# A change to a kernel

A Trainium2 kernel in raw Bass. Each change is traced through the code before it is run; then its result is given, and at the end why.

## The inputs

From the reference program:

~~~python
D_MODEL = 1024
BATCH = 1
SEQ = 128
DEPTH = 2
DEC_BATCH = 1
DEC_SEQ = 512
PAST_LEN = 128
GRID_W = 64
N_BRANCH = 4
BR_W = 512
H_A = 4
DK_A = 128
DV_A = 128
CHUNK = 64
CONV_K = 3
HY_BANDS = 16
HY_EMB = 1 + 2 * HY_BANDS
HY_FF = 64
H_C = 4
DH_C = 128
WIN_R = 8
WIN_C = 16
H_D = 4
DQK_D = 64
DV_D = 128
Q_BLOCK = 128
ROPE_BASE = 10000.0
EPS = 1e-6
N_A = 4 * BR_W + 4 * H_A
N_B = 4 * BR_W
N_C = 4 * BR_W
N_D = 4 * BR_W
N_IN = N_A + N_B + N_C + N_D
kernel_name = 'hybrid_prefix_diffusion_trunk_step'
~~~

The reference program's inputs, by name, type and shape:

~~~text
x_prompt: float32 [1, 128, 1024]
x_sample: float32 [1, 512, 1024]
state_gdn: float32 [1, 2, 2, 4, 128, 128]
cache_nat_kv: float32 [1, 2, 2, 4, 128, 128]
cache_diff_kv: float32 [1, 2, 2, 4, 128, 128]
c: float32 [1, 1024]
c_ctx: float32 [1024]
w_mod: float32 [2, 1024, 3072]
b_mod: float32 [2, 3072]
g_pre: float32 [2, 1024]
g_post: float32 [2, 1024]
w_in: float32 [2, 1024, 8208]
gdn_conv: float32 [2, 3, 1536]
gdn_a_log: float32 [2, 2, 4]
gdn_dt_bias: float32 [2, 2, 4]
gdn_norm: float32 [2, 128]
hy_conv: float32 [2, 3, 1536]
hy_w1: float32 [2, 33, 64]
hy_b1: float32 [2, 64]
hy_w2: float32 [2, 64, 64]
hy_b2: float32 [2, 64]
hy_w3: float32 [2, 64, 1024]
hy_b3: float32 [2, 1024]
hy_decay: float32 [2, 1024]
hy_skip: float32 [2, 2, 512]
nat_rpb: float32 [2, 4, 15, 31]
diff_lam: float32 [2, 4, 64]
diff_norm: float32 [2, 128]
w_branch: float32 [2, 4, 512, 1024]
w_merge: float32 [2, 1024, 4096]
b_merge: float32 [2, 4096]
w_out: float32 [2, 1024, 1024]
~~~

## The kernel

This version passes the check below. Parts that the changes do not touch are left out, as marked.

~~~python
import concourse.bass as bass
from concourse import mybir
from contextlib import ExitStack
import math
import numpy as np
DEPTH, D, NT, SAMPLE, PROMPT = 2, 1024, 640, 512, 128
HALF = NT // 2
TILES, KT, HEADS, W = 5, 8, 4, 128
GRID_W, WIN_R, WIN_C = 64, 8, 16
BANDS, HY_EMB, HY_FF = 16, 33, 64
EPS = 1e-6
LEVELS = 7
SP1 = NT + 1
CONV_TILE = [0, 128, 256, 384, 513]
BIAS_W = 14 * GRID_W
RING, SPLITS = 2, 2
MOD_RING = 4
UNIT, MERGE_BLOCKS = 4, 12
MOD_BLOCKS, BRANCH_BLOCKS, OUT_BLOCKS = 24, HEADS * UNIT + MERGE_BLOCKS, 8
BRANCH_PROJ = HEADS * UNIT + 8
SPLIT_BLOCKS = 4 * BRANCH_BLOCKS + OUT_BLOCKS
# ... lines 22 to 26 left out
def program(nc, I, O):
    f32, f32r, u8 = mybir.dt.float32, mybir.dt.float32r, mybir.dt.uint8
    ALU, ACT, AX = mybir.AluOpType, mybir.ActivationFunctionType, mybir.AxisListType
    ctx = ExitStack()
    with ctx:
        def sb(name, shape, dt=f32):
            return ctx.enter_context(nc.sbuf_tensor(name, [shape[0], int(np.prod(shape[1:]))], dt))
# ... lines 34 to 40 left out
        h_hi_v, h_lo_v = view(h_hi, KT, NT), view(h_lo, KT, NT)
# ... lines 42 to 49 left out
        tmp640 = sb("tmp640", [128, NT])
# ... lines 51 to 55 left out
        swap = sb("swap", [128, 128])
        dist = sb("dist", [128, TILES])
        neg_half = sb("neg_half", [128, 16])
# ... lines 59 to 68 left out
        lam_s = sb("lam_s", [128, 8])
# ... lines 70 to 78 left out
        stat = sb("stat", [128, 64])
        AREA = 16800
        area = sb("area", [128, AREA])
        class Area:
            def __init__(self, at=0):
                self.at = at
            def take(self, *dims):
                n = int(np.prod(dims))
                v = view(area, *dims, at=self.at)
                self.at += n
                assert self.at <= AREA, self.at
                return v
        psum_a = [ctx.enter_context(nc.psum_tensor(f"proj{i}", [128, 1024], f32)) for i in range(2)]
        M = ctx.enter_context(nc.psum_tensor("mix", [128, 2048], f32))
# ... lines 93 to 100 left out
            def at(self, layer, n):
                return layer * (self.per * self.step) + n * self.step + self.first
        def held(eng):
            eng.sem_inc(passed[eng.engine.name], 1)
        def per_unit(name, k=1, step=1, first=0):
            return Signal(name, HEADS * k, step=step, first=first)
        raw_in = [Signal(f"raw_in{s}", MOD_BLOCKS // MOD_RING + (SPLIT_BLOCKS // RING if s < RING else 0), step=16)
                  for s in range(MOD_RING)]
        hi_ready = Signal("weight_hi_ready", SPLIT_BLOCKS, first=RING)
        lo_ready = Signal("weight_lo_ready", SPLIT_BLOCKS, first=RING)
        block_done = Signal("block_done", SPLIT_BLOCKS, first=SPLITS)
        proj_taken = Signal("proj_taken", 4 * BRANCH_PROJ + OUT_BLOCKS, first=2)
# ... lines 113 to 117 left out
        rope_in = [Signal(f"rope_in{i}", 1, step=16) for i in range(2)]
# ... lines 119 to 152 left out
        A_s_out, A_stored = per_unit("A_s_out", step=16), per_unit("A_stored")
        A_o, A_ot, A_y = per_unit("A_o"), per_unit("A_ot"), per_unit("A_y")
        B_const = [Signal(f"B_const{i}", 1, step=16) for i in range(4)]
        B_conv = per_unit("B_conv", 3)
        B_win, B_filt_mm, B_filt = per_unit("B_win"), per_unit("B_filt_mm"), per_unit("B_filt")
        B_h_mm, B_h = per_unit("B_h_mm"), per_unit("B_h")
        B_tr, B_vt, B_u, B_y0, B_inv = (per_unit(n, 2) for n in ("B_tr", "B_vt", "B_u", "B_yf", "B_inv"))
        B_z1, B_y = per_unit("B_z1"), per_unit("B_y")
        def attention(n, dma, once, each):
            return {**{k: per_unit(f"{n}_{k}", step=16) for k in dma}, **{k: per_unit(f"{n}_{k}") for k in once},
# ... lines 163 to 171 stand in the diff
        gate_diag, gate_mm, gate_bc = Signal("gate_diag", 1), Signal("gate_mm", 1), Signal("gate_bc", 1)
        y_sq, y_rn, x_new = Signal("y_sq", 1), Signal("y_rn", 1), Signal("x_new", 1)
        x_back = Signal("x_back", 1, step=16)
        x_reload = Signal("x_reload", 1, step=16)
        x_out = Signal("x_out", 0, step=16)
        pre = Area()
        x_tm = pre.take(TILES, D)
        x_n_v = pre.take(TILES, D)
# ... lines 180 to 183 left out
        end = Area(TILES * D)
# ... lines 185 to 199 left out
        X = a.take(2, TILES, 128)
# ... lines 201 to 203 left out
        S = a.take(2, 128)
# ... lines 205 to 219 left out
        bo = Area(B_over)
        vt_b, Yf, z1 = bo.take(TILES, 128), bo.take(8, 128), bo.take(NT)
        t1, t2 = view(tmp640, 4, 128), view(gate_sg_t, 4, 128)
        c_ = Area()
        qT, kT, vT, gT = c_.take(NT), c_.take(NT), c_.take(NT), c_.take(NT)
        v_t = c_.take(TILES, 128)
        k_p = c_.take(128)
        ctx_k, ctx_v = c_.take(128), c_.take(128)
        bias = c_.take(BIAS_W)
# ... lines 229 to 238 stand in the diff
            return v.rearrange("p (b c) -> p b c", b=2)
        def raw_uses(n):
            return n // RING + (MOD_BLOCKS // MOD_RING + 1)
        def base(b):
# ... lines 243 to 249 stand in the diff
        def start(eng):
            eng.wait_ge(started, 1)
        block = ctx.enter_context(nc.Block())
        @block.sync
        def _(sp):
            for s in Signal.all:
                if s.per and s.first:
                    sp.sem_inc(s.sem, s.first)
            sp.drain().then_inc(started, 1)
            start(sp)
            with sp.Fori(0, DEPTH) as layer:
                def load(slot, src):
                    sp.dma_start(raw[:, slot, :, :], src.rearrange("p (k c) -> p k c", k=KT)).then_inc(raw_in[slot].sem, raw_in[slot].step)
# ... lines 263 to 290 left out
        def _(pool):
            P = nc.gpsimd
            start(pool)
            for dst, src in ((ident, I["ident"]), (ones, I["ones"]), (tri_t, I["tri"]), (strict_t, I["strict"]),
                             (level_in, I["level"]), (swap, I["swap"]), (dist, I["dist"]), (small_t, I["small"]),
                             (vecs_t, I["vecs"]), (cond_raw, I["cond"])):
                pool.dma_start(dst[:, :], src).then_inc(consts_in.sem, 16)
            P.memset(neg_half[:, :], -0.5).then_inc(exponent_set.sem, exponent_set.step)
            pool.dma_start(x_tm[:, 0:4, :], I["x_sample"].rearrange("(t p) d -> p t d", p=128)).then_inc(x_in.sem, x_in.step)
            pool.dma_start(x_tm[:, 4, :], I["x_prompt"]).then_inc(x_in.sem, x_in.step)
            pool.dma_start(O["x"][0:SAMPLE, :], I["x_sample"]).then_inc(x_out.sem, 16)
            pool.dma_start(O["x"][SAMPLE:NT, :], I["x_prompt"]).then_inc(x_out.sem, 16)
            pool.wait_ge(x_out.sem, 32)
# ... lines 304 to 313 stand in the diff
                pool.dma_start(hy_w12[0:HY_FF, :], I["w12"][layer, :, :]).then_inc(layer_in2[2].sem, layer_in2[2].step)
                pool.dma_start(feat[:, :], I["feat"]).then_inc(layer_in2[3].sem, layer_in2[3].step)
                power(layer, x_sq, 1, x_rn, 5)
                pool.wait_ge(h_ready.sem, h_ready.at(layer, KT))
                held(pool)
                pool.wait_ge(hid_sin.sem, hid_sin.at(layer, 2))
                held(pool)
                P.memset(pad, 0.0).then_inc(pad_zero.sem, pad_zero.step)
                with pool.Fori(0, HEADS) as h:
# ... lines 323 to 325 left out
                    pool.dma_start(S, I["state"][layer, h, :, :].rearrange("p (a b) -> p a b", a=2)).then_inc(A_s_in.sem, A_s_in.step)
# ... lines 327 to 349 left out
                with pool.Fori(0, HEADS) as h:
                    pool.wait_ge(C["y"].sem, C["y"].at(layer, h))
                    held(pool)
                    pool.dma_start(ctx_k, I["nat_kT"][layer, h, :, :]).then_inc(C["in0"].sem, C["in0"].step)
                    pool.dma_start(ctx_v, I["nat_v"][layer, h, :, :]).then_inc(C["in1"].sem, C["in1"].step)
                    pool.dma_start(bias, I["bias"][layer, h, :, :]).then_inc(C["in2"].sem, C["in2"].step)
                    pool.wait_ge(C["vt"].sem, C["vt"].at(layer, h + 1))
                    held(pool)
                    pool.dma_start(O["nat"][layer, 0, h, :, :], k_p).then_inc(C["kv0"].sem, C["kv0"].step)
                    pool.dma_start(O["nat"][layer, 1, h, :, :], v_t[:, 4, :]).then_inc(C["kv1"].sem, C["kv1"].step)
                    pool.wait_ge(C["kv0"].sem, C["kv0"].at(layer, h + 1))
                    held(pool)
                    pool.wait_ge(C["kv1"].sem, C["kv1"].at(layer, h + 1))
                    held(pool)
                    P.drain().then_inc(C["stored"].sem, C["stored"].step)
                pool.wait_ge(C["y"].sem, C["y"].at(layer, HEADS))
# ... lines 366 to 386 stand in the diff
                power(layer, y_sq, 1, y_rn, 5)
                pool.wait_ge(x_new.sem, x_new.at(layer, 1))
                held(pool)
                pool.dma_start(O["x"].rearrange("(t p) d -> p t d", p=128), x_tm).then_inc(x_back.sem, x_back.step)
                pool.wait_ge(x_back.sem, x_back.at(layer, 1))
                held(pool)
        @block.tensor
        def _(pe):
# ... lines 395 to 397 left out
            def mm(out, l, r, start=True, stop=True):
                return T.matmul(out, l, r, start=start, stop=stop)
            def tr(out, src):
                return T.transpose(out, src, ident[:, :])
            def product(static, act_hi, act_lo, kts, w0, out, part=None):
                s = static % SPLITS
                pairs = ((w_hi, act_hi), (w_hi, act_lo), (w_lo, act_hi))
                for k in part or range(kts):
                    for j, (w, t) in enumerate(pairs):
                        a, z = (k == 0 and j == 0), (k == kts - 1 and j == 2)
                        mm(out[:, 0:HALF], w[:, s, w0 + k, :], t[:, k, 0:HALF], a, z)
                        last = mm(out[:, 512:512 + HALF], w[:, s, w0 + k, :], t[:, k, HALF:NT], a, z)
                return last
            def project(layer, n, p, static, pstatic, parts=None):
# ... lines 412 to 418 left out
                def piece(i):
                    last = product(*args, part=range(i * KT // parts, (i + 1) * KT // parts))
                    if i == parts - 1:
                        last.then_inc(block_done.sem, block_done.step)
                return piece
            with pe.Fori(0, DEPTH) as layer:
# ... lines 425 to 459 left out
                for k in range(KT):
                    cols = slice(16 * k, 16 * k + 16)
# ... lines 462 to 466 left out
                piece = project(layer, 0, 0, 0, 0, 4)
# ... lines 468 to 484 left out
                def unit(b, h, j, parts=None):
                    return project(layer, h * UNIT + (base(b) + j), h * UNIT + (pbase(b) + j), j, j, parts)
                pe.wait_ge(ab_done.sem, ab_done.at(layer, 1))
                held(pe)
                with pe.Fori(0, HEADS) as h:
# ... lines 490 to 498 left out
                    piece = unit(0, h, 4, 4)
# ... lines 500 to 621 left out
                with pe.Fori(0, HEADS) as h:
# ... lines 623 to 628 left out
                    piece = unit(1, h, 3, 2)
# ... lines 630 to 654 left out
                with pe.Fori(0, HEADS) as h:
# ... lines 656 to 661 left out
                    tr(M[:, 1664:1792], kT[:, SAMPLE:NT]).then_inc(C["tr"].sem, C["tr"].step)
                    for i in range(3):
                        pe.wait_ge(C[f"in{i}"].sem, C[f"in{i}"].at(layer, h + 1))
                    def scores(m):
                        if m:
                            pe.wait_ge(C["mx"].sem, C["mx"].at(layer, h * 5 + m))
                        q = qT[:, 128 * m:128 * m + 128]
                        if m < 4:
                            mm(M[:, 0:512], q, kT[:, 0:SAMPLE])
                            mm(M[:, 512:640], q, ctx_k).then_inc(C["s"].sem, C["s"].step)
                        else:
                            mm(M[:, 512:640], q, kT[:, SAMPLE:NT]).then_inc(C["s"].sem, C["s"].step)
                    scores(0)
                    unit(2, h, 3)
                    pe.wait_ge(C["vt"].sem, C["vt"].at(layer, h + 1))
                    for m in range(5):
                        if m < 4:
                            scores(m + 1)
                        if m < 4:
                            if m % 2 == 0:
                                piece = unit(2, h, 4 + m // 2, 2)
                            piece(m % 2)
                        pe.wait_ge(C["pn"].sem, C["pn"].at(layer, h * 5 + (m + 1)))
                        if m:
                            pe.wait_ge(C["pt"].sem, C["pt"].at(layer, h * 5 + m))
                        for t in range(0 if m < 4 else 4, TILES):
                            last = tr(M[:, 1024 + 128 * t:1152 + 128 * t], s_buf[:, m % 2, 128 * t:128 * t + 128])
                        last.then_inc(C["pt_mm"].sem, C["pt_mm"].step)
                    pe.wait_ge(C["pt"].sem, C["pt"].at(layer, h * 5 + 5))
                    pe.wait_ge(C["mx"].sem, C["mx"].at(layer, h * 5 + 5))
                    for t in range(TILES):
# ... lines 693 to 748 stand in the diff
                    if n == 0:
                        pe.wait_ge(merged_step.sem, merged_step.at(layer, 32))
                    if n >= 2:
                        pe.wait_ge(ytm.sem, ytm.at(layer, n - 1))
                    for t in range(TILES):
                        last = tr(M[:, 1024 * (n % 2) + 128 * t:1024 * (n % 2) + 128 * t + 128],
                                  y_cm[:, n % 2, 128 * t:128 * t + 128])
                    last.then_inc(yt_mm.sem, yt_mm.step)
                pe.wait_ge(gate_diag.sem, gate_diag.at(layer, 1))
                pe.wait_ge(proj_taken.sem, proj_taken.at(layer, pbase(4)))
# ... lines 759 to 769 left out
        def _(act):
            A = nc.scalar
# ... lines 772 to 774 left out
            def copy(out, x, scale=1.0):
                return A.activation(out, x, ACT.Copy, scale=scale)
            def split_hi(layer, n, static):
                r, s = static % RING, static % SPLITS
                act.wait_ge(raw_in[r].sem, raw_in[r].at(layer, raw_uses(n)))
                act.wait_ge(block_done.sem, block_done.at(layer, n - SPLITS + 1))
                copy(w_hi[:, s, :, :], raw[:, r, :, :]).then_inc(hi_ready.sem, hi_ready.step)
            def taken(instruction):
                instruction.then_inc(proj_taken.sem, proj_taken.step)
            act.wait_ge(x_in.sem, 2 * x_in.step)
            with act.Fori(0, DEPTH) as layer:
                def rows(g):
# ... lines 787 to 835 left out
                def unit_hi(b, h, j):
                    split_hi(layer, h * UNIT + (base(b) + j), j)
# ... lines 838 to 875 left out
                def merge(b):
                    def pair(i, q, ahead=True):
                        n = i * 6 + (base(b) + HEADS * UNIT + 3 * q)
                        step = i * 4 + (8 * b + 2 * q)
                        for s in range(2):
                            act.wait_ge(block_done.sem, block_done.at(layer, n + s + 1))
                            act.wait_ge(merged_step.sem, merged_step.at(layer, step + s - 1))
                            taken(A.activation(halves(gate_sg[:, s, :]), banks(psum_a[s]), ACT.Sigmoid,
                                               bias=vecs[:, layer, bass.ds(i * 4 + (V_BMERGE + 8 * b + 2 * q + s), 1)]))
# ... lines 885 to 918 left out
                def evacuate(b, X_, h):
                    for j, dst in enumerate((qT, kT, vT)):
                        taken(copy(halves(dst), banks(head_block(b, h, j)), (128.0 if b == 2 else 64.0) ** -0.5 if j == 0 else 1.0))
                    act.wait_ge(X_["tr"].sem, X_["tr"].at(layer, h + 1))
                    act.wait_ge(X_["stored"].sem, X_["stored"].at(layer, h))
                    copy(v_t, M[:, 1024:1664].rearrange("p (t c) -> p t c", t=5))
                    copy(k_p, M[:, 1664:1792]).then_inc(X_["vt"].sem, X_["vt"].step)
                def gate(b, X_, h):
                    p = head_block(b, h, 3)
                    act.wait_ge(X_["y"].sem, X_["y"].at(layer, h))
                    taken(A.activation(halves(gT), banks(p), ACT.Silu))
                with act.Fori(0, HEADS) as h:
                    evacuate(2, C, h)
                    def probs(m):
                        act.wait_ge(C["mx"].sem, C["mx"].at(layer, h * 5 + (m + 1)))
                        cols = slice(0 if m < 4 else SAMPLE, NT)
                        A.activation(s_buf[:, m % 2, cols], s_buf[:, m % 2, cols], ACT.Exp, bias=stat[:, m:m + 1],
                                               accum_out=stat[:, 8 + m:9 + m]).then_inc(C["p"].sem, C["p"].step)
                    probs(0)
                    gate(2, C, h)
                    for m in range(5):
                        if m < 4:
                            probs(m + 1)
                        act.wait_ge(C["pt_mm"].sem, C["pt_mm"].at(layer, h * 5 + (m + 1)))
                        if m < 4:
                            copy(PT[:, :, 128 * m:128 * m + 128], M[:, 1024:1664].rearrange("p (t c) -> p t c", t=5)).then_inc(C["pt"].sem, C["pt"].step)
                        else:
                            copy(PTp, M[:, 1536:1664]).then_inc(C["pt"].sem, C["pt"].step)
                        if m in (1, 3):
# ... lines 948 to 976 stand in the diff
                copy(gate_b[:, 1, :], psum_a[1][:, :]).then_inc(gate_bc.sem, gate_bc.step)
                for n in range(OUT_BLOCKS):
                    act.wait_ge(block_done.sem, block_done.at(layer, base(4) + n + 1))
                    if n >= 2:
                        act.wait_ge(yt_mm.sem, yt_mm.at(layer, n - 1))
                    taken(copy(halves(y_cm[:, n % 2, :]), banks(psum_a[n % 2])))
                    if n < OUT_BLOCKS - 2:
                        split_hi(layer, base(4) + n + 2, n + 2)
                act.wait_ge(ytm.sem, ytm.at(layer, OUT_BLOCKS))
                held(act)
                for t in range(TILES):
                    A.drain()
# ... lines 989 to 991 left out
        def _(dve):
# ... lines 993 to 999 left out
            def mul(out, a_, b_):
                return tt(out, a_, b_, ALU.mult)
            def add(out, a_, b_):
                return tt(out, a_, b_, ALU.add)
            def fence():
                held(dve)
                dve.drain()
            def over(v, *shape):
                return v.to_broadcast([128, *shape])
            def per_tile(cols):
                return over(cols.unsqueeze(2), TILES, 128)
            def all_tiles(mask):
                return over(mask.unsqueeze(1), TILES, 128)
            def split_lo(layer, n, static):
                r, s = static % RING, static % SPLITS
                dve.wait_ge(raw_in[r].sem, raw_in[r].at(layer, raw_uses(n)))
                dve.wait_ge(hi_ready.sem, hi_ready.at(layer, n + 1))
                tt(w_lo[:, s, :, :], raw[:, r, :, :], w_hi[:, s, :, :].bitcast(f32), ALU.subtract).then_inc(lo_ready.sem, lo_ready.step)
            def split_y(h, sig):
                fence()
                V.tensor_copy(y_hi[:, h, :], tmp640[:, :])
                fence()
                tt(y_lo[:, h, :], tmp640[:, :], y_hi[:, h, :].bitcast(f32), ALU.subtract).then_inc(sig.sem, sig.step)
            def unit_lo(layer, b, h, j):
                split_lo(layer, h * UNIT + (base(b) + j), j)
            def rms(layer, tile, sq, ss, rn, n_ss, done):
                mul(sq, tile, tile)
                fence()
                V.tensor_reduce(stat[:, 0:5], sq, AX.X, ALU.add)
                fence()
                V.tensor_scalar(stat[:, 0:5], stat[:, 0:5], 1.0 / 128, EPS, ALU.mult, ALU.add).then_inc(ss.sem, ss.step)
                dve.wait_ge(rn.sem, rn.at(layer, n_ss))
                mul(tile, tile, per_tile(stat[:, 0:5])).then_inc(done.sem, done.step)
            with dve.Fori(0, DEPTH) as layer:
# ... lines 1034 to 1310 left out
                with dve.Fori(0, HEADS) as h:
# ... lines 1312 to 1316 left out
                            dve.wait_ge(C["pt_mm"].sem, C["pt_mm"].at(layer, h * 5 + (m - 1)))
# ... lines 1318 to 1322 left out
                        V.tensor_reduce(stat[:, m:m + 1], s if m < 4 else s[:, SAMPLE:NT], AX.X, ALU.max, negate=True).then_inc(C["mx"].sem, C["mx"].step)
                    logits(0)
                    unit_lo(layer, 2, h, 5)
                    for m in range(5):
# ... lines 1327 to 1329 left out
                        V.reciprocal(stat[:, 16 + m:17 + m], stat[:, 8 + m:9 + m])
                        fence()
                        cols = slice(0 if m < 4 else SAMPLE, NT)
                        V.tensor_scalar(s_buf[:, m % 2, cols], s_buf[:, m % 2, cols], stat[:, 16 + m:17 + m], None, ALU.mult).then_inc(C["pn"].sem, C["pn"].step)
                        if m in (2, 4):
                            unit_lo(layer, 2, h, 5 + m // 2)
                    dve.wait_ge(C["pv"].sem, C["pv"].at(layer, h + 1))
                    fence()
# ... lines 1338 to 1390 stand in the diff
                for n in range(OUT_BLOCKS):
                    if n < OUT_BLOCKS - 2:
                        split_lo(layer, base(4) + n + 2, n + 2)
                    dve.wait_ge(yt_mm.sem, yt_mm.at(layer, n + 1))
                    V.tensor_copy(y_tm[:, :, 128 * n:128 * n + 128],
                                         M[:, 1024 * (n % 2):1024 * (n % 2) + NT].rearrange("p (t c) -> p t c", t=5)).then_inc(ytm.sem, ytm.step)
                dve.wait_ge(y_ss.sem, y_ss.at(layer, 1))
                V.tensor_scalar(stat[:, 0:5], stat[:, 0:5], 1.0 / D, EPS, ALU.mult, ALU.add).then_inc(y_sq.sem, y_sq.step)
# ... lines 1399 to 1405 left out
def layouts(x):
    f = lambda n: np.ascontiguousarray(np.asarray(x[n]))
    A = np.ascontiguousarray
# ... lines 1409 to 1419 left out
    rows = lambda v: np.broadcast_to(v.reshape(1, DEPTH, -1), (128, DEPTH, v.size // DEPTH))
# ... lines 1421 to 1436 left out
    nat, diff = f("cache_nat_kv")[0], f("cache_diff_kv")[0]
# ... lines 1438 to 1444 left out
    bias = np.concatenate([half(1), half(0)], 2)
# ... lines 1446 to 1499 left out
def kernel(**inputs):
# ... lines 1501 to 1505 left out
    I = {k[3:]: nc.dram_tensor(k, v.shape, mybir.dt.from_np(v.dtype), kind="ExternalInput").ap() for k, v in arrays.items()}
    f32 = mybir.dt.float32
    shapes = {"x": (NT, D), "state": (DEPTH, HEADS, 128, 256), "nat": (DEPTH, 2, HEADS, 128, 128), "diff": (DEPTH, 2, HEADS, 128, 128)}
    O = {k: nc.dram_tensor(f"out_{k}", s, f32, kind="ExternalOutput").ap() for k, s in shapes.items()}
# ... lines 1510 to 1514 left out
~~~

## The check

Each version is built for the chip and then run in the instruction-level simulator with its race detector on. The run must end, and the outputs must be finite and agree with the reference within bounds. A version can fail by a data race, a semaphore race, a deadlock, NaN or inf, wrong values, a read of memory that it has not written, or a refusal by the build. The simulator fills memory that was never written with NaN and refuses most reads of bytes that still belong to an earlier tile.

## Change 1, to the kernel above

~~~diff
--- before.py
+++ after.py
@@ -163,9 +163,10 @@
                     **{k: per_unit(f"{n}_{k}", 5) for k in each}}
         C = attention("C", ("in0", "in1", "in2", "kv0", "kv1"), ("tr", "vt", "pv", "y", "stored"),
                       ("s", "mx", "p", "pn", "pt_mm", "pt"))
-        Dd = attention("D", ("in0", "in1", "kv0", "kv1"), ("tr", "vt", "rope", "ss", "rn", "on", "ot", "y", "stored"),
+        Dd = attention("D", ("in0", "in1", "kv0", "kv1"), ("tr", "vt", "rope", "ss", "rn", "on", "ot", "ox", "y", "stored"),
                        ("s", "p", "pn", "pt_mm", "pt", "pv", "o"))
         Dd["mx"] = per_unit("D_mx", 10)
+        Dd["sw"] = per_unit("D_sw", 4, step=16)
         br_mm, merged_step = Signal("branch_mm", 16), Signal("merged_step", 32, first=2)
         m_split = Signal("merged_split", KT)
         yt_mm, ytm = Signal("y_t", OUT_BLOCKS), Signal("y_tm", OUT_BLOCKS)
@@ -229,10 +230,16 @@
         s_buf = c_.take(4, NT)
         PT = c_.take(TILES, 512)
         PTp = c_.take(128)
-        d_o = c_.take(TILES, 128)
-        d_sq = c_.take(NT)
-        cosT, sinT = c_.take(512), c_.take(512)
-        rope_tmp = c_.take(512)
+        d_ = Area()
+        D_qk, D_g, D_v = ([d_.take(*dims) for _ in range(2)] for dims in ((2, NT), (NT,), (TILES + 1, 128)))
+        D_ck, D_cv = ([d_.take(128) for _ in range(2)] for _ in range(2))
+        D_vT, D_sw = d_.take(NT), d_.take(2, 512)
+        D_p = d_.take(2, 2, NT)
+        D_PT = d_.take(TILES + 1, 128)
+        d_o = d_.take(TILES, 128)
+        d_sq = d_.take(NT)
+        cosT, sinT = d_.take(512), d_.take(512)
+        D_STAT = 56
         def banks(p, at=0):
             return p[:, at:at + 1024].rearrange("p (b c) -> p b c", b=2)[:, :, 0:HALF]
         def halves(v):
@@ -243,7 +250,10 @@
             return b * BRANCH_BLOCKS
         def pbase(b):
             return b * BRANCH_PROJ
-        D_scores = (psum_a[1][:, 0:NT], M[:, 1024:1024 + NT])
+        D_scores = (M[:, 0:NT], M[:, 1024:1024 + NT])
+        D_six = M[:, :].rearrange("p (b c) -> p b c", b=2)[:, :, NT:1024]
+        D_tile = [M[:, x:x + 128] for x in (640, 768, 896, 1664, 1792, 1920)]
+        D_pv = D_tile[TILES]
         AB_AT, GC_AT = 1664, 1792
         N_CONST = 10 * 16
         started = ctx.enter_context(nc.semaphore("started"))
@@ -304,10 +314,10 @@
             pool.wait_ge(consts_in.sem, N_CONST)
             pool.wait_ge(level_cast.sem, 1)
             pool.wait_ge(exponent_set.sem, 1)
-            def power(layer, start_sig, n_wait, done_sig, cols):
+            def power(layer, start_sig, n_wait, done_sig, cols, at=0):
                 pool.wait_ge(start_sig.sem, start_sig.at(layer, n_wait))
                 held(pool)
-                P.tensor_tensor(stat[:, 0:cols], stat[:, 0:cols], neg_half[:, 0:cols], ALU.pow).then_inc(done_sig.sem, done_sig.step)
+                P.tensor_tensor(stat[:, at:at + cols], stat[:, at:at + cols], neg_half[:, 0:cols], ALU.pow).then_inc(done_sig.sem, done_sig.step)
             with pool.Fori(0, DEPTH) as layer:
                 pool.dma_start(lam_in[:, :], I["lam"][layer, :, :].to_broadcast([128, 256])).then_inc(layer_in2[0].sem, layer_in2[0].step)
                 pool.dma_start(ab_w[:, :], I["ab_w"][layer, :, :]).then_inc(layer_in2[1].sem, layer_in2[1].step)
@@ -366,21 +376,35 @@
                 held(pool)
                 pool.dma_start(cosT, I["cos"]).then_inc(rope_in[0].sem, rope_in[0].step)
                 pool.dma_start(sinT, I["sin"]).then_inc(rope_in[1].sem, rope_in[1].step)
-                with pool.Fori(0, HEADS) as h:
-                    pool.wait_ge(Dd["y"].sem, Dd["y"].at(layer, h))
+                def D_context(h):
+                    pool.wait_ge(Dd["y"].sem, Dd["y"].at(layer, max(h - 1, 0)))
                     held(pool)
-                    pool.dma_start(ctx_k, I["diff_kT"][layer, h, :, :]).then_inc(Dd["in0"].sem, Dd["in0"].step)
-                    pool.dma_start(ctx_v, I["diff_v"][layer, h, :, :]).then_inc(Dd["in1"].sem, Dd["in1"].step)
+                    pool.dma_start(D_ck[h % 2], I["diff_kT"][layer, h, :, :]).then_inc(Dd["in0"].sem, Dd["in0"].step)
+                    pool.dma_start(D_cv[h % 2], I["diff_v"][layer, h, :, :]).then_inc(Dd["in1"].sem, Dd["in1"].step)
+                def D_swap(h):
+                    pool.wait_ge(proj_taken.sem, proj_taken.at(layer, h * UNIT + (pbase(3) + 2)))
+                    held(pool)
+                    pool.wait_ge(Dd["rope"].sem, Dd["rope"].at(layer, h))
+                    held(pool)
+                    for r in range(4):
+                        pool.dma_start(D_sw[32 * r:32 * r + 32], D_qk[h % 2][32 * (r ^ 1):32 * (r ^ 1) + 32, :, 0:SAMPLE]).then_inc(Dd["sw"].sem, Dd["sw"].step)
+                D_context(0)
+                D_swap(0)
+                for h in range(HEADS):
                     pool.wait_ge(Dd["vt"].sem, Dd["vt"].at(layer, h + 1))
                     held(pool)
-                    pool.dma_start(O["diff"][layer, 0, h, :, :], k_p).then_inc(Dd["kv0"].sem, Dd["kv0"].step)
-                    pool.dma_start(O["diff"][layer, 1, h, :, :], v_t[:, 4, :]).then_inc(Dd["kv1"].sem, Dd["kv1"].step)
+                    pool.dma_start(O["diff"][layer, 0, h, :, :], D_v[h % 2][:, TILES, :]).then_inc(Dd["kv0"].sem, Dd["kv0"].step)
+                    pool.dma_start(O["diff"][layer, 1, h, :, :], D_v[h % 2][:, 4, :]).then_inc(Dd["kv1"].sem, Dd["kv1"].step)
+                    if h < HEADS - 1:
+                        D_context(h + 1)
                     pool.wait_ge(Dd["kv0"].sem, Dd["kv0"].at(layer, h + 1))
                     held(pool)
                     pool.wait_ge(Dd["kv1"].sem, Dd["kv1"].at(layer, h + 1))
                     held(pool)
                     P.drain().then_inc(Dd["stored"].sem, Dd["stored"].step)
-                    power(layer, Dd["ss"], h + 1, Dd["rn"], 5)
+                    if h < HEADS - 1:
+                        D_swap(h + 1)
+                    power(layer, Dd["ss"], h + 1, Dd["rn"], 5, D_STAT)
                 pool.wait_ge(Dd["y"].sem, Dd["y"].at(layer, HEADS))
                 held(pool)
                 pool.dma_start(x_tm, O["x"].rearrange("(t p) d -> p t d", p=128)).then_inc(x_reload.sem, x_reload.step)
@@ -693,56 +717,100 @@
                         mm(M[:, 0:512], v_t[:, t, :] if t < 4 else ctx_v, PT[:, t, :], t == 0, t == 4)
                     mm(M[:, 512:640], v_t[:, 4, :], PTp).then_inc(C["pv"].sem, C["pv"].step)
                 merge(2, C["y"])
-                with pe.Fori(0, HEADS) as h:
-                    unit(3, h, 2)
-                    pe.wait_ge(Dd["y"].sem, Dd["y"].at(layer, h))
-                    pe.wait_ge(merged_step.sem, merged_step.at(layer, 24))
+                def quarter(b, u, i):
+                    n, p = base(b) + u, pbase(b) + u
+                    if i == 0:
+                        pe.wait_ge(hi_ready.sem, hi_ready.at(layer, n + 1))
+                        pe.wait_ge(lo_ready.sem, lo_ready.at(layer, n + 1))
+                        pe.wait_ge(proj_taken.sem, proj_taken.at(layer, p - 1))
+                    last = product(u, h_hi_v, h_lo_v, KT, 0, psum_a[u % 2], part=(2 * i, 2 * i + 1))
+                    if i == 3:
+                        last.then_inc(block_done.sem, block_done.step)
+                def D_values(h):
                     pe.wait_ge(proj_taken.sem, proj_taken.at(layer, h * UNIT + (pbase(3) + 3)))
-                    mm(M[:, 0:512], swap[:, :], qT[:, 0:SAMPLE])
-                    mm(M[:, 512:1024], swap[:, :], kT[:, 0:SAMPLE])
+                    if h:
+                        pe.wait_ge(Dd["o"].sem, Dd["o"].at(layer, h * 5))
                     for t in range(TILES):
-                        tr(M[:, 1024 + 128 * t:1152 + 128 * t], vT[:, 128 * t:128 * t + 128])
-                    tr(M[:, 1664:1792], kT[:, SAMPLE:NT]).then_inc(Dd["tr"].sem, Dd["tr"].step)
-                    for i in range(2):
-                        pe.wait_ge(Dd[f"in{i}"].sem, Dd[f"in{i}"].at(layer, h + 1))
-                    unit(3, h, 3)
-                    pe.wait_ge(proj_taken.sem, proj_taken.at(layer, h * UNIT + (pbase(3) + 4)))
-                    pe.wait_ge(Dd["rope"].sem, Dd["rope"].at(layer, h + 1))
-                    pe.wait_ge(Dd["vt"].sem, Dd["vt"].at(layer, h + 1))
-                    def scores(m):
-                        if m:
-                            pe.wait_ge(Dd["p"].sem, Dd["p"].at(layer, h * 5 + m))
-                        for i in range(2):
-                            rows = slice(64 * i, 64 * i + 64)
-                            q = qT[rows, 128 * m:128 * m + 128]
-                            if m < 4:
-                                mm(D_scores[i][:, 0:SAMPLE], q, kT[rows, 0:SAMPLE])
-                            last = mm(D_scores[i][:, SAMPLE:NT], q, ctx_k[rows, :] if m < 4 else kT[rows, SAMPLE:NT])
-                        last.then_inc(Dd["s"].sem, Dd["s"].step)
-                    scores(0)
-                    piece = unit(3, h, 4, 4)
-                    for m in range(5):
+                        tr(D_tile[t], D_vT[:, 128 * t:128 * t + 128])
+                    tr(D_pv, D_qk[h % 2][:, 1, SAMPLE:NT]).then_inc(Dd["tr"].sem, Dd["tr"].step)
+                def D_score(h, m):
+                    i = h * 5 + m
+                    if m == 0:
+                        pe.wait_ge(Dd["rope"].sem, Dd["rope"].at(layer, h + 1))
+                        pe.wait_ge(Dd["in0"].sem, Dd["in0"].at(layer, h + 1))
+                    if i:
+                        pe.wait_ge(Dd["p"].sem, Dd["p"].at(layer, i))
+                    for j in range(2):
+                        rows = slice(64 * j, 64 * j + 64)
+                        q, k = D_qk[h % 2][rows, 0, 128 * m:128 * m + 128], D_qk[h % 2][rows, 1, :]
                         if m < 4:
-                            scores(m + 1)
-                            piece(m)
-                        pe.wait_ge(Dd["pn"].sem, Dd["pn"].at(layer, h * 5 + (m + 1)))
-                        if m:
-                            pe.wait_ge(Dd["o"].sem, Dd["o"].at(layer, h * 5 + m))
-                        first = 0 if m < 4 else 4
-                        for t in range(first, TILES):
-                            last = tr(M[:, 128 * t:128 * t + 128], s_buf[:, 2 * (m % 2), 128 * t:128 * t + 128])
-                        last.then_inc(Dd["pt_mm"].sem, Dd["pt_mm"].step)
-                        pe.wait_ge(Dd["pt"].sem, Dd["pt"].at(layer, h * 5 + (m + 1)))
-                        for t in range(first, TILES):
-                            v = ctx_v if (t == 4 and m < 4) else v_t[:, t, :]
-                            last = mm(M[:, NT:NT + 128], PT[:, t, 0:128], v, t == first, t == 4)
-                        last.then_inc(Dd["pv"].sem, Dd["pv"].step)
-                    pe.wait_ge(Dd["p"].sem, Dd["p"].at(layer, h * 5 + 5))
-                    unit(3, h, 5)
+                            mm(D_scores[j][:, 0:SAMPLE], q, k[:, 0:SAMPLE])
+                        last = mm(D_scores[j][:, SAMPLE:NT], q, D_ck[h % 2][rows, :] if m < 4 else k[:, SAMPLE:NT])
+                    last.then_inc(Dd["s"].sem, Dd["s"].step)
+                def D_turn(h, m):
+                    i = h * 5 + m
+                    pe.wait_ge(Dd["pn"].sem, Dd["pn"].at(layer, i + 1))
+                    if m == 0 and h:
+                        pe.wait_ge(Dd["ox"].sem, Dd["ox"].at(layer, h))
+                    if m == 0:
+                        pe.wait_ge(Dd["vt"].sem, Dd["vt"].at(layer, h + 1))
+                    for t in range(0 if m < 4 else 4, TILES):
+                        last = tr(D_tile[t], D_p[:, i % 2, 0, 128 * t:128 * t + 128])
+                    last.then_inc(Dd["pt_mm"].sem, Dd["pt_mm"].step)
+                def D_mix(h, m):
+                    i = h * 5 + m
+                    if m == 0:
+                        pe.wait_ge(Dd["in1"].sem, Dd["in1"].at(layer, h + 1))
+                    if m:
+                        pe.wait_ge(Dd["o"].sem, Dd["o"].at(layer, i))
+                    pe.wait_ge(Dd["pt"].sem, Dd["pt"].at(layer, i + 1))
+                    first = 0 if m < 4 else 4
+                    for t in range(first, TILES):
+                        v = D_cv[h % 2] if (t == 4 and m < 4) else D_v[h % 2][:, t, :]
+                        last = mm(D_pv, D_PT[:, t, :], v, t == first, t == 4)
+                    last.then_inc(Dd["pv"].sem, Dd["pv"].step)
+                def D_out(h):
                     pe.wait_ge(Dd["on"].sem, Dd["on"].at(layer, h + 1))
+                    if h < HEADS - 1:
+                        pe.wait_ge(Dd["vt"].sem, Dd["vt"].at(layer, h + 2))
                     for t in range(TILES):
-                        last = tr(M[:, 128 * t:128 * t + 128], d_o[:, t, :])
+                        last = tr(D_tile[t], d_o[:, t, :])
                     last.then_inc(Dd["ot"].sem, Dd["ot"].step)
+                unit(3, 0, 2)
+                unit(3, 0, 3)
+                pe.wait_ge(merged_step.sem, merged_step.at(layer, 24))
+                D_values(0)
+                D_score(0, 0)
+                for h in range(HEADS):
+                    last_head = h == HEADS - 1
+                    def fill(i):
+                        quarter(3, 4 * h + 4 + i // 4, i % 4)
+                    D_score(h, 1)
+                    fill(0)
+                    if h:
+                        D_out(h - 1)
+                    fill(1)
+                    D_turn(h, 0)
+                    fill(2)
+                    D_mix(h, 0)
+                    for m in range(1, 5):
+                        if m < 4:
+                            D_score(h, m + 1)
+                        elif not last_head:
+                            D_score(h + 1, 0)
+                        fill(m + 2 if last_head else 3 * m)
+                        D_turn(h, m)
+                        if not last_head:
+                            fill(3 * m + 1)
+                        D_mix(h, m)
+                        if not last_head:
+                            fill(3 * m + 2)
+                    if last_head:
+                        fill(7)
+                    else:
+                        D_values(h + 1)
+                        fill(15)
+                D_out(HEADS - 1)
                 merge(3, Dd["y"])
                 def back(n):
                     pe.wait_ge(proj_taken.sem, proj_taken.at(layer, pbase(4) + n + 1))
@@ -948,29 +1016,70 @@
                             unit_hi(2, h, 6 + m // 2)
                 merge(2)
                 act.wait_ge(C["stored"].sem, C["stored"].at(layer, HEADS))
-                with act.Fori(0, HEADS) as h:
-                    evacuate(3, Dd, h)
-                    gate(3, Dd, h)
-                    def probs(m):
-                        if m >= 2:
-                            act.wait_ge(Dd["pt_mm"].sem, Dd["pt_mm"].at(layer, h * 5 + (m - 1)))
-                        cols = slice(0 if m < 4 else SAMPLE, NT)
-                        for i in range(2):
-                            act.wait_ge(Dd["mx"].sem, Dd["mx"].at(layer, h * 10 + (2 * m + i + 1)))
-                            last = A.activation(s_buf[:, 2 * (m % 2) + i, cols], D_scores[i][:, cols], ACT.Exp,
-                                                bias=stat[:, 2 * m + i:2 * m + i + 1], accum_out=stat[:, 16 + 2 * m + i:17 + 2 * m + i])
-                        last.then_inc(Dd["p"].sem, Dd["p"].step)
-                    probs(0)
+                def D_hi(u):
+                    split_hi(layer, base(3) + u, u)
+                def D_block(u):
+                    act.wait_ge(block_done.sem, block_done.at(layer, base(3) + u + 1))
+                    return banks(psum_a[u % 2])
+                def D_take(h, j):
+                    p = D_block(h * UNIT + j)
+                    if j < 2:
+                        taken(copy(halves(D_qk[h % 2][:, j, :]), p, 64.0 ** -0.5 if j == 0 else 1.0))
+                    elif j == 2:
+                        taken(copy(halves(D_vT), p))
+                    else:
+                        taken(A.activation(halves(D_g[h % 2]), p, ACT.Silu))
+                def D_values(h):
+                    act.wait_ge(Dd["tr"].sem, Dd["tr"].at(layer, h + 1))
+                    if h >= 2:
+                        act.wait_ge(Dd["stored"].sem, Dd["stored"].at(layer, h - 1))
+                    copy(D_v[h % 2].rearrange("p (b t) c -> p b (t c)", b=2), D_six).then_inc(Dd["vt"].sem, Dd["vt"].step)
+                def D_probs(h, m):
+                    i = h * 5 + m
+                    if i >= 2:
+                        act.wait_ge(Dd["pt_mm"].sem, Dd["pt_mm"].at(layer, i - 1))
+                    cols = slice(0 if m < 4 else SAMPLE, NT)
+                    for j in range(2):
+                        act.wait_ge(Dd["mx"].sem, Dd["mx"].at(layer, 2 * i + j + 1))
+                        last = A.activation(D_p[:, i % 2, j, cols], D_scores[j][:, cols], ACT.Exp,
+                                            bias=stat[:, 2 * m + j:2 * m + j + 1], accum_out=stat[:, 16 + 2 * m + j:17 + 2 * m + j])
+                    last.then_inc(Dd["p"].sem, Dd["p"].step)
+                def D_turned(h, m):
+                    i = h * 5 + m
+                    act.wait_ge(Dd["pt_mm"].sem, Dd["pt_mm"].at(layer, i + 1))
+                    if i:
+                        act.wait_ge(Dd["pv"].sem, Dd["pv"].at(layer, i))
+                    if m < 4:
+                        copy(D_PT.rearrange("p (b t) c -> p b (t c)", b=2), D_six).then_inc(Dd["pt"].sem, Dd["pt"].step)
+                    else:
+                        copy(D_PT[:, 4, :], D_tile[4]).then_inc(Dd["pt"].sem, Dd["pt"].step)
+                for j in range(4):
+                    D_take(0, j)
+                    if j >= 2:
+                        D_hi(j + 2)
+                D_values(0)
+                D_probs(0, 0)
+                for h in range(HEADS):
+                    last_head = h == HEADS - 1
                     for m in range(5):
-                        act.wait_ge(Dd["pt_mm"].sem, Dd["pt_mm"].at(layer, h * 5 + (m + 1)))
-                        if m:
-                            act.wait_ge(Dd["pv"].sem, Dd["pv"].at(layer, h * 5 + m))
-                        f = 0 if m < 4 else 4
-                        copy(PT[:, f:TILES, 0:128], M[:, 128 * f:NT].rearrange("p (t c) -> p t c", c=128)).then_inc(Dd["pt"].sem, Dd["pt"].step)
                         if m < 4:
-                            probs(m + 1)
-                    unit_hi(3, h, 6)
-                    unit_hi(3, h, 7)
+                            D_probs(h, m + 1)
+                        elif not last_head:
+                            D_probs(h + 1, 0)
+                        D_turned(h, m)
+                        if last_head and m == 1:
+                            D_block(16)
+                            D_hi(18)
+                        if not last_head and 1 <= m < 4:
+                            D_take(h + 1, m - 1)
+                            D_hi(4 * h + 5 + m)
+                    if last_head:
+                        D_block(17)
+                        D_hi(19)
+                    else:
+                        D_values(h + 1)
+                        D_take(h + 1, 3)
+                        D_hi(4 * h + 9)
                 merge(3)
                 act.wait_ge(gate_mm.sem, gate_mm.at(layer, 1))
                 copy(gate_b[:, 0, :], psum_a[0][:, :])
@@ -1338,53 +1447,80 @@
                     mul(tmp640[:, :], M[:, 0:NT], gT)
                     split_y(h, C["y"])
                 merge(2)
-                with dve.Fori(0, HEADS) as h:
-                    unit_lo(layer, 3, h, 4)
-                    dve.wait_ge(rope_in[0].sem, rope_in[0].at(layer, 1))
-                    dve.wait_ge(rope_in[1].sem, rope_in[1].at(layer, 1))
-                    dve.wait_ge(Dd["tr"].sem, Dd["tr"].at(layer, h + 1))
-                    for i, x_ in enumerate((qT, kT)):
-                        mul(rope_tmp, M[:, 512 * i:512 * i + 512], sinT)
-                        mul(x_[:, 0:SAMPLE], x_[:, 0:SAMPLE], cosT)
-                        fence()
-                        last = add(x_[:, 0:SAMPLE], x_[:, 0:SAMPLE], rope_tmp)
-                        if i == 0:
-                            fence()
-                    last.then_inc(Dd["rope"].sem, Dd["rope"].step)
-                    unit_lo(layer, 3, h, 5)
-                    def maxima(m):
-                        dve.wait_ge(Dd["s"].sem, Dd["s"].at(layer, h * 5 + (m + 1)))
-                        first = 0 if m < 4 else SAMPLE
-                        for i in range(2):
-                            V.tensor_reduce(stat[:, 2 * m + i:2 * m + i + 1], D_scores[i][:, first:NT], AX.X, ALU.max,
-                                            negate=True).then_inc(Dd["mx"].sem, Dd["mx"].step)
-                    def weigh(m):
-                        dve.wait_ge(Dd["pv"].sem, Dd["pv"].at(layer, h * 5 + (m + 1)))
-                        V.tensor_scalar(d_o[:, m, :], M[:, NT:NT + 128], stat[:, 32 + 2 * m:33 + 2 * m], None, ALU.mult).then_inc(Dd["o"].sem, Dd["o"].step)
-                    maxima(0)
+                def D_lo(u):
+                    split_lo(layer, base(3) + u, u)
+                def D_rope(h):
+                    dve.wait_ge(Dd["sw"].sem, Dd["sw"].at(layer, 4 * h + 4))
+                    qk = D_qk[h % 2][:, :, 0:SAMPLE]
+                    mul(D_sw, D_sw, over(sinT.unsqueeze(1), 2, SAMPLE))
+                    mul(qk, qk, over(cosT.unsqueeze(1), 2, SAMPLE))
+                    fence()
+                    add(qk, qk, D_sw).then_inc(Dd["rope"].sem, Dd["rope"].step)
+                def D_max(h, m):
+                    i = h * 5 + m
+                    dve.wait_ge(Dd["s"].sem, Dd["s"].at(layer, i + 1))
+                    first = 0 if m < 4 else SAMPLE
+                    for j in range(2):
+                        V.tensor_reduce(stat[:, 2 * m + j:2 * m + j + 1], D_scores[j][:, first:NT], AX.X, ALU.max,
+                                        negate=True).then_inc(Dd["mx"].sem, Dd["mx"].step)
+                def D_combine(h, m):
+                    i = h * 5 + m
+                    dve.wait_ge(Dd["p"].sem, Dd["p"].at(layer, i + 1))
+                    first = 0 if m < 4 else SAMPLE
+                    sums, rec = stat[:, 16 + 2 * m:18 + 2 * m], stat[:, 32 + 2 * m:34 + 2 * m]
+                    p0, p1 = (D_p[:, i % 2, j, first:NT] for j in range(2))
+                    V.reciprocal(rec, sums)
+                    fence()
+                    V.scalar_tensor_tensor(stat[:, 48 + m:49 + m], sums[:, 0:1], rec[:, 1:2], lam_s[:, 4:5], ALU.mult, ALU.mult)
+                    fence()
+                    V.scalar_tensor_tensor(p0, p1, stat[:, 48 + m:49 + m], p0, ALU.mult, ALU.add).then_inc(Dd["pn"].sem, Dd["pn"].step)
+                def D_weigh(h, m):
+                    i = h * 5 + m
+                    dve.wait_ge(Dd["pv"].sem, Dd["pv"].at(layer, i + 1))
+                    V.tensor_scalar(d_o[:, m, :], D_pv, stat[:, 32 + 2 * m:33 + 2 * m], None, ALU.mult).then_inc(Dd["o"].sem, Dd["o"].step)
+                def D_out(h):
+                    dve.wait_ge(Dd["ot"].sem, Dd["ot"].at(layer, h + 1))
+                    fence()
+                    for c, at in ((slice(0, 384), 640), (slice(384, NT), 1664)):
+                        last = V.scalar_tensor_tensor(tmp640[:, c], M[:, at:at + c.stop - c.start], lam_s[:, 5:6], D_g[h % 2][:, c], ALU.mult, ALU.mult)
+                    last.then_inc(Dd["ox"].sem, Dd["ox"].step)
+                    split_y(h, Dd["y"])
+                for i in range(2):
+                    dve.wait_ge(rope_in[i].sem, rope_in[i].at(layer, 1))
+                D_rope(0)
+                D_max(0, 0)
+                for h in range(HEADS):
+                    last_head = h == HEADS - 1
                     for m in range(5):
-                        dve.wait_ge(Dd["p"].sem, Dd["p"].at(layer, h * 5 + (m + 1)))
-                        first = 0 if m < 4 else SAMPLE
-                        sums, rec = stat[:, 16 + 2 * m:18 + 2 * m], stat[:, 32 + 2 * m:34 + 2 * m]
-                        p0, p1 = s_buf[:, 2 * (m % 2), first:NT], s_buf[:, 2 * (m % 2) + 1, first:NT]
-                        V.reciprocal(rec, sums)
-                        fence()
-                        V.scalar_tensor_tensor(stat[:, 48 + m:49 + m], sums[:, 0:1], rec[:, 1:2], lam_s[:, 4:5], ALU.mult, ALU.mult)
-                        fence()
-                        V.scalar_tensor_tensor(p0, p1, stat[:, 48 + m:49 + m], p0, ALU.mult, ALU.add).then_inc(Dd["pn"].sem, Dd["pn"].step)
+                        if m or not h:
+                            D_combine(h, m)
                         if m:
-                            weigh(m - 1)
+                            D_weigh(h, m - 1)
+                        if m < (3 if last_head else 4):
+                            D_lo(4 * h + 4 + m)
                         if m < 4:
-                            maxima(m + 1)
-                    weigh(4)
-                    fence()
-                    rms(layer, d_o, d_sq.rearrange("p (t c) -> p t c", t=5), Dd["ss"], Dd["rn"], h + 1, Dd["on"])
-                    unit_lo(layer, 3, h, 6)
-                    dve.wait_ge(Dd["ot"].sem, Dd["ot"].at(layer, h + 1))
-                    fence()
-                    V.scalar_tensor_tensor(tmp640[:, :], M[:, 0:NT], lam_s[:, 5:6], gT, ALU.mult, ALU.mult)
-                    split_y(h, Dd["y"])
-                    unit_lo(layer, 3, h, 7)
+                            D_max(h, m + 1)
+                        elif not last_head:
+                            D_max(h + 1, 0)
+                        if m == 0 and h:
+                            D_out(h - 1)
+                        if m == 3 and not last_head:
+                            D_rope(h + 1)
+                    D_weigh(h, 4)
+                    fence()
+                    ss = stat[:, D_STAT:D_STAT + 5]
+                    sq = d_sq.rearrange("p (t c) -> p t c", t=5)
+                    mul(sq, d_o, d_o)
+                    fence()
+                    V.tensor_reduce(ss, sq, AX.X, ALU.add)
+                    fence()
+                    V.tensor_scalar(ss, ss, 1.0 / 128, EPS, ALU.mult, ALU.add).then_inc(Dd["ss"].sem, Dd["ss"].step)
+                    if not last_head:
+                        D_combine(h + 1, 0)
+                    dve.wait_ge(Dd["rn"].sem, Dd["rn"].at(layer, h + 1))
+                    mul(d_o, d_o, per_tile(ss)).then_inc(Dd["on"].sem, Dd["on"].step)
+                D_lo(19)
+                D_out(HEADS - 1)
                 mul(diag, over(ident[:, :].unsqueeze(1), 16, 128),
                     over(gate_post_t[:, :].unsqueeze(2), 16, 128)).then_inc(gate_diag.sem, gate_diag.step)
                 merge(3)
~~~

### Trace

1. Hunks in order.
- Signals: `Dd` gains "ox" (one per head) and "sw" (4 per head, step 16).
- Area: D gets its own `Area()`: paired `D_qk`, `D_g`, `D_v`, `D_ck`, `D_cv`; single `D_vT`, `D_sw`, `D_p`, `D_PT`, `d_o`, `d_sq`, `cosT`, `sinT`; `D_STAT = 56`.
- PSUM: `D_scores` becomes `M[:, 0:640]` and `M[:, 1024:1664]`; `D_tile` takes columns 640, 768, 896, 1664, 1792, 1920; `D_pv` is the last.
- Pool: `power` gains `at`; `D_context`, `D_swap`; Fori becomes a Python loop.
- PE: `quarter`, `D_values`, `D_score`, `D_turn`, `D_mix`, `D_out`, pipelined over heads.
- ACT: `D_hi`, `D_take`, `D_values`, `D_probs`, `D_turned`.
- DVE: `D_lo`, `D_rope`, `D_max`, `D_combine`, `D_weigh`, `D_out`.

2. Space. Offsets: `D_qk` 0 to 2560, `D_g` to 3840, `D_v` to 5376, contexts to 5888, `D_vT` to 6528, `D_sw` to 7552, `D_p` to 10112, `D_PT` to 10880, `d_o` to 11520, `d_sq` to 12160, tables to 13184. `AREA = 16800` closes the capacity question. The first D DMAs into old C bytes wait for `C["y"]` at HEADS, and PE's C reads precede that. ACT's first D writes follow `merge(2)` and `C["stored"]`. Other residents of the area sit in left-out lines.

3. Is every weight block split once? ACT: prologue 4, 5; head 0 gives `4*h + 5 + m` = 6, 7, 8 and then 9; head 1 gives 10 to 13; head 2 gives 14 to 17; head 3 gives 18, 19. DVE: 4 to 15, then 16, 17, 18, and `D_lo(19)`. PE: units 2, 3, then `4*h + 4 + i//4`: 4 to 7, 8 to 11, 12 to 15, 16 and 17. The last head's fills are 0, 1, 2, then 3 to 6, then 7. The sets agree with the removed loops.

4. Is there a cycle? Head 0: `fill(0)` needs lo of unit 4; DVE issues `D_lo(4)` after `D_combine(0,0)`, which needs p 1, produced from score 0. `fill(4)` needs lo 5, after `D_weigh(0,0)`, which needs pv 1; `D_mix(0,0)` is already issued. `D_take(1,2)` needs unit 6, ended by `fill(11)`, after `D_mix(0,3)`, whose pt 4 ACT gives earlier. `D_score(1,0)` needs rope 2, which needs sw 8; Pool needs proj_taken of head 1's k, given by `D_take(1,1)` at m=2. At the turn, `D_values(1)` needs o 5 from `D_weigh(0,4)`, and `D_out(0)` needs on 1; Pool reaches `power` after `D_swap(1)`. Head 3 has no successor waits. No cycle appears.

5. Buffer reuse. `d_o`: `D_weigh(1,0)` waits for pv 6, and `D_mix(1,0)` follows `D_out(0)` on PE. `D_v[0]` for head 2 waits for `stored` at 1. `D_sw` waits for `rope`. `D_p[i%2]` waits for `pt_mm` at i-1. `stat` 56 to 60 stays inside 64 and clear of 48 to 52. These close.

6. Shapes. `D_six` is [128, 2, 384]; `D_v` rearranged is [128, 2, 3*128]. Tiles 0 to 2 lie at 640 and tiles 3 to 5 at 1664, and `D_out` reads 384 columns from 640 and 256 from 1664. Tile 5 is k transposed, then a stale but written `D_pv`, copied into an unused slot of `D_PT`. `D_swap` steps partitions only through dim 0. The `scalar_tensor_tensor` calls have at most one PSUM tensor. Legal.

7. Semaphore in0. `D_context(0)` issues in0 DMA number 1. Pool then waits in `D_swap(0)` for proj_taken and for rope at 0, and for vt 1 before `D_context(1)`, whose y wait is `max(0, 0)` = 0. vt 1 comes from PE's `D_values(0)` and ACT, neither of which waits on in0. So DMA 2 can be in flight with DMA 1. The Trainium skill's DMA page says two DMAs sharing one semaphore can fill each other's count. in1 has the same shape, waited at `D_mix(0,0)`. `D_context(2)` is safe: it waits for y 1, and `D_out(0)` on PE follows `D_score(1,0)`. Whether that makes a semaphore race for head 0 of each layer is left open here.

8. PSUM banks. A bank holds 512 fp32 columns: bank 1 is 512 to 1023, bank 3 is 1536 to 2047. `D_scores[0]` covers banks 0 and 1, and `D_scores[1]` covers 2 and 3. `D_tile` 0 to 2 share bank 1 with score columns 512:640; tiles 3 to 5 share bank 3 with 1536:1664. Bytes are disjoint, banks are not. Is each cross-engine pair ordered?

9. First pair: PE `D_turn(0,0)` waits for pn 1 and vt 1, then writes M[640:768] in bank 1. DVE issues `D_combine(0,0)` (pn 1), `D_lo(4)`, then `D_max(0,1)`, which reads M[0:640]. PE has waited for lo 4 in `fill(0)`, but nothing waits for mx or p of m=1. The pair is unordered, with two fills as a timing cushion only.

10. Second pair, without cushion: PE runs `D_mix(0,0)` into `D_pv` = M[1920:2048], bank 3, then at once `D_score(0,2)`, which waits only for p at 2. ACT met that count before `D_turned(0,0)` signalled pt 1, on which `D_mix(0,0)` waited, so it is already satisfied. `D_score(0,2)` writes M[1536:1664], bank 3. DVE's `D_weigh(0,0)` is released by pv 1 and reads M[1920:2048], bank 3. The o wait stands before `D_mix(0,1)`, later on PE. So the DVE read and the PE write in one bank across all quadrants are unordered. The PSUM page of the Trainium skill says such a pair raises a collision even at disjoint columns and must be guarded by bank.

11. It recurs: middle trip, `D_mix(1,2)` then `D_score(1,4)` against `D_weigh(1,2)`. On the last head, after `D_mix(3,2)`, `D_score(3,4)` writes 1536:1664 against `D_weigh(3,2)`. `D_turn(h,m)` also writes 1664 and 1792 before waiting for o at i, which the removed code did before its transposes. ACT's `D_turned(3,4)` and DVE's `D_weigh(3,3)` both read bank 3 without a mutual wait.

12. Weighing. Counts, byte reuse and the wait graph hold. One fault stands: the bank sharing, which no wait orders on any schedule and which steady-state timing invites in every head. The bank conflict ranks first. A byte-only view of PSUM would miss it, leaving some room for a pass. The forecast is a data race through a PSUM bank conflict.

Verdict before the run: it fails with a data race (chance of passing: 36 in 100).

### Result

The version failed with a data race.

~~~text
PsumBankConflict: PSUM bank conflict (core 0): Activation READ(mix) and the earlier PE WRITE(mix) both use PSUM bank 5, partitions 0-31, and nothing orders them: the earlier instruction is PE instruction #6284 and engine Activation is only synchronized with PE instructions through #6282.
Prior Instruction I-4851 :  PE Matmult out=[dt.float32@mix_set+512:[[2048, 128], [1, 128]]] in=[dt.float32@area_set+5376:[[16800, 64], [1, 128]], dt.float32@area_set:[[16800, 64], [1, 128]]] start_tensor_calc=True stop_tensor_calc=True tile_size=(64, 128) tile_position=(0, 0) 
Current Instruction I-8516 : ACT Activation wait:S[D_tr]>=R[Activation_tmp_8513] out=[dt.float32@area_set+3840:[[16800, 128], [1, 768]]] in=[dt.float32@mix_set+640:[[2048, 128], [1024, 2], [1, 384]], 0, 1, 0] func=ActivationFunctionType.Copy  update:S[D_vt]++1
~~~

## Trying a fix

The message pairs ACT's copy of `D_six` in `D_values(0)` with PE's context matmul in `D_score(0, 0)`, which reads `D_ck[0]` at area column 5376 and writes mix columns 512:640. Bank 5 is mix columns 512:1024, because the projections hold banks 0 to 3. `D_tr` covers PE #6282; #6283 and #6284 follow without waiting for `vt`. The new `D_scores` and `D_tile` caused this, and it is another pair of the sharing in steps 8 to 11. Scores need 1280 columns and tiles 768, filling all 2048, so no layout inside `M` separates them. Waits must alternate scores, turns, mixes and value copies by bank, keeping fills and head overlap. For step 7's context DMAs the patch also waits for the earlier completion before reissue.

~~~diff
--- before.py
+++ after.py
@@ -380,4 +380,8 @@
                     pool.wait_ge(Dd["y"].sem, Dd["y"].at(layer, max(h - 1, 0)))
                     held(pool)
+                    if h:
+                        for i in range(2):
+                            pool.wait_ge(Dd[f"in{i}"].sem, Dd[f"in{i}"].at(layer, h))
+                            held(pool)
                     pool.dma_start(D_ck[h % 2], I["diff_kT"][layer, h, :, :]).then_inc(Dd["in0"].sem, Dd["in0"].step)
                     pool.dma_start(D_cv[h % 2], I["diff_v"][layer, h, :, :]).then_inc(Dd["in1"].sem, Dd["in1"].step)
@@ -739,4 +743,8 @@
                         pe.wait_ge(Dd["rope"].sem, Dd["rope"].at(layer, h + 1))
                         pe.wait_ge(Dd["in0"].sem, Dd["in0"].at(layer, h + 1))
+                    if i == 0 or m == 1:
+                        pe.wait_ge(Dd["vt"].sem, Dd["vt"].at(layer, h + 1))
+                    if i > 1:
+                        pe.wait_ge(Dd["o"].sem, Dd["o"].at(layer, i - 1))
                     if i:
                         pe.wait_ge(Dd["p"].sem, Dd["p"].at(layer, i))
@@ -751,4 +759,7 @@
                     i = h * 5 + m
                     pe.wait_ge(Dd["pn"].sem, Dd["pn"].at(layer, i + 1))
+                    pe.wait_ge(Dd["p"].sem, Dd["p"].at(layer, min(i + 2, HEADS * 5)))
+                    if i:
+                        pe.wait_ge(Dd["o"].sem, Dd["o"].at(layer, i))
                     if m == 0 and h:
                         pe.wait_ge(Dd["ox"].sem, Dd["ox"].at(layer, h))
@@ -774,4 +785,5 @@
                     if h < HEADS - 1:
                         pe.wait_ge(Dd["vt"].sem, Dd["vt"].at(layer, h + 2))
+                        pe.wait_ge(Dd["p"].sem, Dd["p"].at(layer, (h + 1) * 5 + 2))
                     for t in range(TILES):
                         last = tr(D_tile[t], d_o[:, t, :])
~~~

Each PE write to a shared bank now follows the ACT and DVE reads before it, and those reads are ordered through PE. The awaited `p`, `o` and `vt` counts come from work whose own inputs PE has already issued, including across the head turn and on the last head, where `p` stops at 20. The main risks are a cycle through the left-out weight loads, or a further race that the first message hid in left-out area users. Chance of passing: 77 in 100.

The patched version passed the check.

The run confirms the added order on the reported pair and on its neighbours, with no cycle; the patched version was not run on a chip. The patch cures the fault and keeps the fills and the head overlap. It gives up issuing a turn before the next block's `D_probs` is done. Some waits repeat others: the `o` wait left in `D_mix` is now covered by the one in `D_turn`. The Pool hunk for `in0` and `in1` is not proven alone.

## Why change 1 failed

The Trainium skill's PSUM page gives the deciding rule: two engines must be ordered by bank × quadrant, not by address. By that page overlapping accesses collide on a chip even at disjoint columns, with wrong reads, so the result on a chip would be harmed when the two overlap. Before the change, PE waited for `Dd["vt"]` before `scores(0)`; the `if i == 0 or m == 1` wait restores that order.

The trace in hindsight. The outcome is right, but the pair named is not the reported one. Step 8 decided it: "Bytes are disjoint, banks are not." Steps 9 to 11 then tested later pairs and never `D_values(0)` against `D_score(0, 0)`, which PE meets first. Their pairs are unordered in the code too (not run alone). The patched version guards them with waits for `p` at i + 2 and for `o` at i - 1 and i.

Step 7's reason in "`D_context(2)` is safe" does not cover `in1`: `D_mix(1,0)`, which waits for `in1` at 2, follows `D_out(0)` on PE, so y 1 does not order it. The patched version makes Pool wait for the earlier `in0` and `in1` counts before it issues the next DMAs, so each later increment is ordered after the counted ones. Step 2 left other area residents to unprinted lines.

To carry over. When a change makes PSUM tiles share a bank or drops a wait between their users, list every access per bank and 32-partition quadrant. Any two accesses there by different engines need an order, by one wait or by a chain of waits. Include the prologue before the pipelined loop.
